# A change to a kernel

A Trainium2 kernel in raw Bass. Each change is traced through the code before it is run; then its result is given, and at the end why.

## The inputs

From the reference program:

~~~python
D_MODEL = 1024
BATCH = 1
SEQ = 512
DEPTH = 1
DEC_BATCH = 1
DEC_SEQ = 64
PAST_LEN = 512
CHUNK = 64
EPS = 1e-6
MIX_W = D_MODEL
SSD_W = MIX_W // 2
S5_W = MIX_W - SSD_W
SSD_HEAD_DIM = 64
SSD_HEADS = SSD_W // SSD_HEAD_DIM
SSD_GROUPS = 2
SSD_STATE = 128
CONV_K = 4
CONV_CH = SSD_W + 2 * SSD_GROUPS * SSD_STATE
S5_GROUP_CH = 16
S5_GROUPS = S5_W // S5_GROUP_CH
S5_STATE = 64
N_PROJ = SSD_W + CONV_CH + SSD_HEADS + S5_W
MEM_LEN = 256
X_HEADS = 4
X_HEAD_DIM = D_MODEL // X_HEADS
N_EXPERT_GROUPS = 4
EXPERTS_PER_GROUP = 8
N_EXPERTS = N_EXPERT_GROUPS * EXPERTS_PER_GROUP
TOP_K_INNER = 2
EXPERT_FF = 256
kernel_name = "hymba_ssd_s5_memxattn_hmoe_stream_step"
~~~

The reference program's inputs, by name, type and shape:

~~~text
x_prompt: float32 [1, 512, 1024]
x_sample: float32 [1, 64, 1024]
cache_conv: float32 [1, 1, 3, 1024]
state_ssd: float32 [1, 1, 8, 64, 128]
state_s5_re: float32 [1, 1, 32, 64]
state_s5_im: float32 [1, 1, 32, 64]
cache_mem_k: float32 [1, 1, 256, 4, 256]
cache_mem_v: float32 [1, 1, 256, 4, 256]
mem_prompt: float32 [1, 256, 1024]
norm_mix: float32 [1, 1024]
w_in: float32 [1, 1024, 2056]
conv_w: float32 [1, 4, 1024]
conv_b: float32 [1, 1024]
dt_bias: float32 [1, 8]
a_log: float32 [1, 8]
d_skip: float32 [1, 8]
ssd_norm: float32 [1, 512]
s5_a_re: float32 [1, 32, 64]
s5_a_im: float32 [1, 32, 64]
s5_log_dt: float32 [1, 32]
s5_b_re: float32 [1, 32, 64, 16]
s5_b_im: float32 [1, 32, 64, 16]
s5_c_re: float32 [1, 32, 16, 64]
s5_c_im: float32 [1, 32, 16, 64]
s5_d: float32 [1, 32, 16]
s5_w_glu: float32 [1, 512, 512]
w_out: float32 [1, 1024, 1024]
norm_x: float32 [1, 1024]
norm_mem: float32 [1, 1024]
w_q: float32 [1, 1024, 1024]
w_k: float32 [1, 1024, 1024]
w_v: float32 [1, 1024, 1024]
w_o: float32 [1, 1024, 1024]
norm_ffn: float32 [1, 1024]
w_router_group: float32 [1, 1024, 4]
b_router_group: float32 [1, 4]
w_router_expert: float32 [1, 1024, 4, 8]
b_router_expert: float32 [1, 4, 8]
w_gate: float32 [1, 32, 1024, 256]
w_up: float32 [1, 32, 1024, 256]
w_down: float32 [1, 32, 256, 1024]
norm_final: float32 [1024]
~~~

## The kernel

This version passes the check below. Parts that the changes do not touch are left out, as marked.

~~~python
from contextlib import ExitStack
import concourse.bass as bass
from concourse import mybir
ALU = mybir.AluOpType
ACT = mybir.ActivationFunctionType
AX = mybir.AxisListType
F32 = mybir.dt.float32
I32 = mybir.dt.int32
U32 = mybir.dt.uint32
P = 128
D = 1024
KD = D // P
NP, NS = 512, 64
T = NP + NS
TOK = [(0, 128), (128, 128), (256, 128), (384, 128), (512, 64)]
NT = len(TOK)
HALF = T // 2
EPS = 1e-6
SSD_W, S5_W = 512, 512
HEADS, HD, NST = 8, 64, 128
CONV_K, CONV_CH = 4, 1024
N_PROJ = 2056
COL_Z, COL_XBC, COL_DT, COL_U = 0, 512, 1536, 1544
GRP, GC, SN = 32, 16, 64
Q8 = 8
NJ = T // Q8
PAIRS = GRP // 2
SUP = NJ // 8
MEM, XH, XD = 256, 4, 256
NG, EG, NE, FF = 4, 8, 32, 256
CW = 256
SLOTS = 6
CONV_COLS = 3 + NP + 3 + NS
# ... lines 34 to 40 stand in the diff
PASSES = -(-T // CAP)
SETS = 5
BODY = 4
SKIP = float(1 << 12)
FAR = -1e30
O_STEP = NT + 2
Q_FILL = {0: [(4, 0), (5, 0)], 1: [(6, 0)], 2: [(7, 0)], 3: [(4, 1)], 4: [(5, 1)], 5: [(6, 1)], 6: [(7, 1)]}
LATE = [4, 0, 1, 2, 3]
BY_PE = [2, 3]
Q_FIRST = [(m, h) for m in range(4) for h in range(2)][1:]
TWO_PI = 6.283185307179586
PI_A, PI_B, PI_C = 6.28125, 0.0019350051879882812, 3.0199159819e-07
MAGIC = 12582912.0
AS_GIVEN = ["x_prompt", "x_sample", "cache_mem_v", "norm_x", "norm_ffn", "norm_final", "w_gate", "w_up", "w_down"]
RETURNED = [("y_prompt", (1, NP, D)), ("y_sample", (1, NS, D)), ("conv", (P, 48)), ("ssd", (2, P, HEADS * HD)),
            ("s5", (P, 64)), ("mem_k", (P, KD * MEM)), ("mem_v", (MEM, D))]
def plan_psum():
    plan = []
    def add(stage, who, *index):
        plan.append((stage, index, who))
    add("u", "dve", 0, 0)
    add("u", "dve", 1, 0)
    add("xss", "act", 0)
    add("u", "dve", 2, 0)
    add("xss", "act", 1)
    add("u", "dve", 3, 0)
    for m in range(4):
        add("u", "dve", m, 1)
    for m in range(4):
        for h in range(2):
            add("z", "act", m, h)
    for b in range(8):
        add("wT", "dve" if b % 2 else "act", b)
    for b in range(8):
        add("v", "dve", b)
    add("dtf", "act")
    add("tap", "act")
    add("dt", "dve")
    for m in range(8):
        for h in range(2):
            add("xbc", "act", m, h)
    for i in range(5):
        if i < 4:
            for g2 in range(2):
                add("y", "act", i, g2)
        if i >= 1:
            for h in range(2):
                add("yT", "dve", i - 1, h)
    for m in range(4):
        for h in range(2):
            add("glu", "act", m, h)
    add("mss", "act")
    def prep(c):
        add("tot", "act", c)
        add("cs", "act", c)
        for hg in range(2):
            add("seg", "act", c, hg)
        add("cb", "dve", c)
        add("xs", "dve", c)
        add("bt", "act", c)
    prep(0)
    for c in range(NT):
        if c + 1 < NT:
            prep(c + 1)
        if c > 0:
            add("yoff", "dve", c)
        add("ydiag", "dve", c)
        add("state", "dve", c)
        if c < 4:
            add("v_mem", "act", c, 0)
            add("v_mem", "act", c, 1)
    for c in range(2):
        add("k_mem", "act", c, 0)
        add("k_mem", "act", c, 1)
    add("ssq", "dve")
    add("k_mem", "act", 2, 0)
    add("k_mem", "act", 2, 1)
    add("rbc", "dve", 0)
    add("rbc", "dve", 1)
    add("k_mem", "act", 3, 0)
# ... lines 121 to 167 left out
def build(nc, a, o):
# ... lines 169 to 178 left out
    with ExitStack() as ctx:
# ... lines 180 to 309 left out
        before = passing.take(NT, NE)
# ... lines 311 to 395 left out
        gx_copied, gy_copied = sem("gather_index_copied"), sem("scatter_index_copied")
# ... lines 397 to 401 left out
        yo_act, yo_dve = sem("rows_by_act"), sem("rows_by_dve")
# ... lines 403 to 477 left out
        def _(sp):
# ... lines 479 to 573 left out
            def rows_scattered(p):
                first = p * (LAST + 1)
                for b in range(2):
                    sp.wait_ge(scattered[b], 16 * (first + LAST + 1) - 16 * b)
                    sp.sem_inc(rows_seen, 1)
# ... lines 579 to 605 left out
        def _(pool):
# ... lines 607 to 654 left out
                if c >= 2:
                    wait_filled(pool, "state", c - 2)
                pool.tensor_tensor(XDE[b][0:L], XDT[b][0:L],
                                   expo[0:L, b, 0:HEADS].unsqueeze(2).to_broadcast([L, HEADS, HD]), ALU.mult)\
                    .then_inc(xde_ready, 1)
            pool.wait_ge(da_ready, 1)
            wait_filled(pool, "xbc", 7, 1)
            spread_decays(1)
            wait_filled(pool, "y", 3, 1)
            spread_decays(0)
            pool.wait_ge(conv_done, 8)
            skip_product(0)
            skip_product(1)
            for c in range(NT):
                decayed_inputs(c)
                if c + 2 < NT:
                    spread_decays(c + 2)
                    skip_product(c + 2)
            for turn_ in range(DEAL):
                step(pool.iota(iot[:, turn_:CAP:DEAL], [[1, CAP // DEAL]], base=turn_ * (CAP // DEAL),
                               channel_multiplier=0))
            step(pool.iota(iot[:, CAP:CAP + NT], [[P, NT]], base=0, channel_multiplier=1))
            step(pool.iota(iot[:, CAP + NT:CAP + 2 * NT], [[2 * P, NT]], base=0, channel_multiplier=2))
            pool.iota(iot[:, CAP + 2 * NT:], [[-1, NE]], base=NE, channel_multiplier=0).then_inc(iota_ready, 1)
            wait_filled(pool, "pv", 2 * NT - 1)
            for b in range(2):
                pool.memset(xg[b][0:XS], 0.0).then_inc(xg_zero, 1)
            pool.wait_ge(xg_zero, 2)
            pool.wait_ge(f_stored[2], 16)
            pool.memset(last_rows, 0.0).then_inc(last_zeroed, 1)
            for i in range(3):
                pool.wait_ge(f_stored[i], 16 * len(range(i, NT, 3)))
            def gather(n, i, p, reused=True):
                b, N = n % 2, NE * p + 2 * i + n
                if reused:
                    pool.wait_ge(turned_x, N - 1)
                    pool.wait_ge(xT_dve, N - 1)
                    pool.sem_inc(waits_done, 1)
                    pool.tensor_copy(cur_x[0:CAP, b:b + 1], idx_x[0:CAP, bass.ds(2 * i + n, 1)]).then_inc(gx_copied, 1)
                    pool.wait_ge(gx_copied, (NE - 2) * p + 2 * i + (n - 1))
                    pool.sem_inc(waits_done, 1)
                    rows_now = cur_x[0:CAP, b:b + 1]
                else:
                    rows_now = idx_x[0:CAP, n:n + 1]
                pool.indirect_dma_start(
                    out=xg[b][0:CAP], out_offset=None, in_=xf_dram[:, :],
                    in_offset=bass.IndirectOffsetOnAxis(ap=rows_now, axis=0),
                    bounds_check=T - 1, oob_is_err=False).then_inc(gathered[b], 16)
            def scatter(n, i, p, reused=True):
                b, N = n % 2, NE * p + 2 * i + n
                if reused:
                    pool.wait_ge(scattered[b], 16 * (NE // 2) * p + 16 * i + 16 * (n // 2) - fewer(b, p))
                    pool.sem_inc(waits_done, 1)
                pool.tensor_copy(cur_y[0:CAP, b:b + 1], idx_y[0:CAP, bass.ds(2 * i + n, 1)]).then_inc(gy_copied, 1)
                pool.wait_ge(gy_copied, N + 1)
                pool.wait_ge(yo_act, N + 2)
                pool.wait_ge(yo_dve, N + 2)
                pool.sem_inc(waits_done, 1)
                pool.indirect_dma_start(
                    out=y2_dram[:, :], out_offset=bass.IndirectOffsetOnAxis(ap=cur_y[0:CAP, b:b + 1], axis=0),
                    in_=yo[b][0:CAP], in_offset=None,
                    bounds_check=2 * T - 1, oob_is_err=False).then_inc(scattered[b], 16)
            def pool_pass(p):
                again = not isinstance(p, int)
                pool.wait_ge(idx_ready, p + 1)
                pool.sem_inc(waits_done, 1)
                for n in range(3):
                    gather(n, 0, p, reused=n >= 2)
                if not again:
                    pool.wait_ge(last_zeroed, 1)
                    pool.indirect_dma_start(
                        out=y2_dram[:, :], out_offset=bass.IndirectOffsetOnAxis(ap=idx_y[0:CAP, NE - 1:NE], axis=0),
                        in_=last_rows, in_offset=None,
                        bounds_check=2 * T - 1, oob_is_err=False).then_inc(zeros_scattered, 16)
                for n in range(3):
                    gather(n + 3, 0, p)
                    scatter(n, 0, p, reused=again or n >= 2)
                with pool.Fori(0, (NE - 6) // 2) as i:
                    for n in range(3, 5):
                        gather(n + 3, i, p)
# ... lines 735 to 740 stand in the diff
            pool_pass(0)
            overflow_passes(pool, pool_pass)
        @block.tensor
        def _(pe):
            def claim(*key):
                j = job[key]
                if j >= 8:
                    who, m = rank[j - 8]
                    pe.wait_ge(emptied[who], m)
                return banks[j % 8]
            def turn(out, in_):
                m = in_.shape[0]
                return pe.transpose(out, in_, ident[0:m, 0:m])
            def turn_rows(stage, t, first, L):
                for h in range(2):
                    ps = claim(stage, t, h)
                    if h == 0:
                        pe.wait_ge(normed, first + t + 1)
                    for k in range(4):
                        kk = 4 * h + k
                        m = turn(ps[:, P * k:P * k + L], rows[0:L, t % 3, P * kk:P * (kk + 1)])
                    m.then_inc(filled, 1)
            pe.wait_ge(ident_ready, 1)
            def project_half(stage, c, mt, h, x, await_k=None):
                ps = claim(stage, mt, h)
                for k in range(KD):
                    if await_k is not None:
                        await_k(k)
                    m = pe.matmul(ps[:, 0:HALF], slot(c)[:, k, P * (mt % 2):P * (mt % 2 + 1)],
                                  x[:, k, HALF * h:HALF * (h + 1)], start=(k == 0), stop=(k == KD - 1))
                m.then_inc(filled, 1)
            def project(stage, first_chunk, m0, m1, x):
                for mt in range(m0, m1):
                    c = first_chunk + mt // 2
                    wait_chunk(pe, c)
                    for h in range(2):
                        project_half(stage, c, mt, h, x)
            def x_squares_total(h):
                ps = claim("xss", h)
                pe.wait_ge(x_summed, h + 1)
                pe.matmul(ps[:, 0:HALF], ones[:, :], squares[h][:, 0, :], start=True, stop=True).then_inc(filled, 1)
            def gained_ready(h, k):
                if k == 0:
                    pe.wait_ge(gained_dve, 4 * (h + 1))
                if k == 4:
                    pe.wait_ge(gained_act, 4 * (h + 1))
            def project_u(mt, h):
                if (mt, h) == (0, 0):
                    pe.wait_ge(u_first_loaded, 16)
                else:
                    wait_chunk(pe, CH_U + mt // 2)
                ps = claim("u", mt, h)
                for k in range(KD):
                    if mt == 0:
                        gained_ready(h, k)
                    m = pe.matmul(ps[:, 0:HALF], slot(CH_U + mt // 2)[:, k, P * (mt % 2):P * (mt % 2 + 1)],
                                  gained[h][:, k, :], start=(k == 0), stop=(k == KD - 1))
                m.then_inc(filled, 1)
            project_u(0, 0)
            project_u(1, 0)
            pe.wait_ge(ones_ready, 1)
            x_squares_total(0)
            project_u(2, 0)
            x_squares_total(1)
            project_u(3, 0)
            for mt in range(4):
                project_u(mt, 1)
            pe.wait_ge(consts, 1)
            def x_normed_ready(h):
                return lambda k: pe.wait_ge(x_normed, 8 * h + k + 1)
            wait_chunk(pe, CH_Z)
            for h in range(2):
                project_half("z", CH_Z, 0, h, xT, x_normed_ready(h))
            project("z", CH_Z, 1, 4, xT)
            for b in range(8):
                ps = claim("wT", b)
                if b == 0:
                    pe.wait_ge(R_ready, 1)
                for i in range(4):
                    q, ri = 2 * b + i // 2, i % 2
# ... lines 821 to 1175 left out
            pe.matmul(ps[:, 0:NE], ones[:, :], before[:, NT - 1, :], start=True, stop=False)
            for k in range(2):
                m = pe.matmul(ps[:, 0:NE], ones[0:NS, :], ind[0:NS, NT - 1, k, :], start=False, stop=(k == 1))
            m.then_inc(filled, 1)
            for who in ("act", "dve"):
                pe.wait_ge(emptied[who], count[who])
            def turn_x(pp, b):
                pe.wait_ge(gathered[b], 16 * pp + 16)
                for k in range(4):
                    m = turn(banks[b][:, CAP * k:CAP * (k + 1)], xg[b][0:CAP, 4 + k::KD])
                m.then_inc(turned_x, 1)
            def turn_first(pp, p):
                turn_x(pp, 0)
                for k in range(4):
                    m = turn(banks[1][:, CAP * k:CAP * (k + 1)], xg[0][0:CAP, k::KD])
                m.then_inc(first_turned, 1)
            def gate_up(N, n, i, p, reused=True):
                s, b = set_of(n), n % 2
                gate, up = [w.rearrange("p (k n) -> p k n", k=KD) for w in WSET[s][0:2]]
                pe.wait_ge(xT_act, N + 1)
                pe.wait_ge(xT_dve, N + 1)
                if reused:
                    pe.wait_ge(hid_ready, N)
                for part, (w, done) in enumerate(((gate, gate_done), (up, gu_done))):
                    wait_expert_chunk(pe, part, n, i, p)
                    for j in range(2):
                        for k in range(KD):
                            for half in range(2):
                                cols = slice(HD * half, HD * (half + 1))
                                m = pe.matmul(banks[2 + part][cols, CAP * j:CAP * (j + 1)], w[:, k, j::2][:, cols],
                                              xgT[b][:, k, 0:CAP], start=(k == 0), stop=(k == KD - 1))
                    m.then_inc(done, 1)
            def down_rows(N, n, i, p, reused=True):
                s, b = set_of(n), n % 2
                down = WSET[s][2]
                pe.wait_ge(hid_ready, N + 1)
                wait_expert_chunk(pe, 2, n, i, p)
                if reused:
                    pe.wait_ge(yo_act, N)
                    pe.wait_ge(yo_dve, N)
                for r in range(3):
                    for j in range(2):
                        for blk, quarter in [(0, r), (1, r), (2, r), (r, 3)]:
                            m = pe.matmul(down_block(b, blk, quarter), hid[b][:, j, DB * blk:min(CAP, DB * (blk + 1))],
                                          down[:, D * j + CW * quarter:D * j + CW * (quarter + 1)],
                                          start=(j == 0), stop=(j == 1))
                    if r > 0:
                        m.then_inc(dn_done, 1)
            def pe_pass(p):
                again = not isinstance(p, int)
                N0 = NE * p
                if again:
                    pe.wait_ge(oh_ready, p + NT)
                    for t in range(NT):
                        m = slot_table(banks[0], t)
                    m.then_inc(slots_filled, 1)
                pe.wait_ge(idx_ready, p + 1)
                turn_first(N0 // 2 if not again else p * (NE // 2), p)
                gate_up(N0, 0, 0, p, reused=again)
                turn_x(p * (NE // 2), 1)
                if not again:
                    pe.wait_ge(last_chosen, 1)
                    for t, (t0, L) in enumerate(TOK):
                        m = turn(banks[6 + t // 4][0:CAP, t0 % 512:t0 % 512 + L], last_oh[0:L, t, :])
                    m.then_inc(last_turned, 1)
                down_rows(N0, 0, 0, p, reused=again)
                if not again:
                    pe.wait_ge(last_copied, 2)
                gate_up(N0 + 1, 1, 0, p)
                turns = (NE - 4) // BODY
                with pe.Fori(0, turns) as i:
                    for n in range(2, 2 + BODY):
                        turn_x(p * (NE // 2) + i * (BODY // 2) + n // 2, n % 2)
                        if n == 2:
                            down_rows(N0 + i * BODY + 1, BODY + 1, i - 1, p)
                        else:
                            down_rows(N0 + i * BODY + (n - 1), n - 1, i, p)
                        gate_up(N0 + i * BODY + n, n, i, p)
                for n in range(NE - 2, NE):
                    turn_x(p * (NE // 2) + n // 2, n % 2)
# ... lines 1256 to 1266 stand in the diff
                for h in range(2):
                    if n == 4 and h == 0:
                        pe.wait_ge(mix_read, 2)
                    ps, cols = banks[(2 * n + h) % 8], slice(512 * h, 512 * (h + 1))
                    m = pe.matmul(ps[0:L, :], last_mix[:, t0:t0 + L], last_rows[:, cols], start=True, stop=not gated)
                    if gated:
                        if h == 0:
                            pe.wait_ge(y2_loaded[t], 16)
                        for k in range(2):
                            m = pe.matmul(ps[0:L, :], diag[:, k, t, :], y2[t][:, k, cols], start=False, stop=(k == 1))
                    m.then_inc(y2_mixed, 1)
        @block.scalar
        def _(act):
            act.dma_start(s5p[:, :, :].rearrange("p k q -> p (k q)"), a["s5_cols"]).then_inc(par_loaded, 16)
            act.dma_start(cols[:, :], a["cols"]).then_inc(cols_loaded, 16)
            act.dma_start(s5d[:, :], a["s5_d"]).then_inc(par_loaded, 16)
            def copy_out(dst, src, *key, scale=1.0, func=ACT.Copy):
                act.activation(dst, src, func, scale=scale).then_inc(emptied["act"], 1)
            def rstd(n):
                L = norm_len(n)
                act.wait_ge(ms_ready, n + 1)
                act.activation(stat[0:L, n, 16:17], stat[0:L, n, 15:16], ACT.Sqrt).then_inc(rstd_ready, 1)
            def turned(stage, t, dst, t0, L):
                for h in range(2):
                    ps = wait_filled(act, stage, t, h)
                    copy_out(dst[:, 4 * h:4 * h + 4, t0:t0 + L], ps[:, :].rearrange("p (k l) -> p k l", k=4)[:, :, 0:L])
            asks = [0]
            def small(out, in_, func, scale=1.0, last=True):
                if last:
                    asks[0] += 1
                act.activation(out, in_, func, scale=scale).then_inc(small_done, 1)
            def square_x(h):
                for k0 in (0, 4):
                    act.wait_ge(xT_loaded[2 * h + k0 // 4], 16)
                    act.activation(squares[h][:, k0:k0 + 4, :], xT[:, k0:k0 + 4, HALF * h:HALF * (h + 1)], ACT.Square)\
                        .then_inc(x_squared, 1)
            def gain_x(h):
                act.wait_ge(xT_loaded[2 * h + 1], 16)
                for k in range(4, 8):
                    act.activation(gained[h][:, k, :], xT[:, k, HALF * h:HALF * (h + 1)], ACT.Copy,
                                   scale=vecT[:, k, 9:10]).then_inc(gained_act, 1)
            def root(dst, src):
                act.activation(dst, src, ACT.Sqrt, scale=1.0 / D, bias=eps_col[:, :]).then_inc(emptied["act"], 1)
            act.wait_ge(small_ask, 1)
            small(s5s[:, 0, :], s5p[:, 2, :], ACT.Exp)
            act.wait_ge(cols_loaded, 16)
            gain_x(0)
            act.wait_ge(small_ask, 2)
            small(s5s[:, 3, :], s5s[:, 1, :], ACT.Exp)
            square_x(0)
            act.wait_ge(small_ask, 3)
            act.activation(s5s[:, 8, :], s5s[:, 7, :], ACT.Sin)
            small(s5s[:, 9, :], s5s[:, 7, :], ACT.Sin, scale=0.5)
            gain_x(1)
            square_x(1)
            act.wait_ge(s5_loaded, 16 * S5_LOADS)
            act.activation(c_t[:, 1], c_t[:, 0], ACT.Copy, scale=-1.0).then_inc(c_ready, 1)
            act.activation(c_t[:, 2], c_t[:, 2], ACT.Copy, scale=-1.0).then_inc(c_ready, 1)
            act.wait_ge(ident_ready, 1)
            for h in range(2):
                ps = wait_filled(act, "xss", h)
                root(x_rms[:, h, :], ps[:, 0:HALF])
            wait_emptied(act, "u", 3, 1)
            for k in range(Q8 // 2, Q8):
                regroup_u(act, k)
            for mt in range(4):
                for h in range(2):
                    ps = wait_filled(act, "z", mt, h)
                    copy_out(mix[:, mt, HALF * h:HALF * (h + 1)], ps[:, 0:HALF], func=ACT.Silu)
            for b in range(0, 8, 2):
                ps = wait_filled(act, "wT", b)
                copy_out(WT[:, 2 * b:2 * b + 2].rearrange("p q r n -> p (q r n)"), ps[:, :])
            ps = wait_filled(act, "dtf")
            for t, (t0, L) in enumerate(TOK):
                p0, c0 = 32 * (t % 4), P * (t // 4)
                m = act.activation(dtT[:, t0:t0 + L], ps[p0:p0 + HEADS, c0:c0 + L], ACT.Copy)
            m.then_inc(emptied["act"], 1)
            ps = wait_filled(act, "tap")
            for part in range(4):
                m = act.activation(tap[0:32, 4 * part:4 * part + 4, :].rearrange("p k c -> p (k c)"),
# ... lines 1347 to 1518 left out
            def act_expert(pp, b, last=False, reused=True, first_pass=False, less=0):
# ... lines 1520 to 1537 left out
                act.activation(out[0:CAP, 0:512], banks[4 + 2 * b][0:CAP, :], ACT.Copy).then_inc(yo_act, 1)
            def act_pass(p):
                first = p * (LAST + 1)
                again = not isinstance(p, int)
                copy_x(first, 0)
                less = 16 if again else 0
                for b in range(2):
                    act_expert(first, b, reused=again, first_pass=not again, less=less)
# ... lines 1546 to 1548 left out
                for b in range(2):
                    act_expert(first + LAST, b, last=(b == 1), first_pass=not again, less=less)
            act.sem_inc(yo_act, 1)
# ... lines 1552 to 1562 left out
        def _(dve):
# ... lines 1564 to 2068 left out
            def dve_rows(n, i, p, reused=True):
# ... lines 2070 to 2078 left out
                dve.tensor_copy(out[0:CAP, 2 * CW:3 * CW], banks[5 + 2 * b][0:CAP, 0:CW]).then_inc(yo_dve, 1)
# ... lines 2080 to 2105 left out
            def dve_pass(p):
                first = p * (LAST + 1)
                again = not isinstance(p, int)
                if again:
# ... lines 2110 to 2120 left out
                if not again:
                    x.then_inc(idx_ready, 1)
                y = dve.tensor_scalar(idx_y[0:CAP, :], table[0:CAP, NE:2 * NE], SKIP, None, ALU.add)
                if again:
# ... lines 2125 to 2129 left out
                for n in range(2):
                    turn_half(n + 1, 0, p, 0, reused=again or n > 0)
                    if n == 0 and not again:
# ... lines 2133 to 2135 left out
                    dve_rows(n, 0, p, reused=again)
# ... lines 2137 to 2149 left out
            dve.sem_inc(yo_dve, 1)
# ... lines 2151 to 2255 left out
~~~

## The check

Each version is built for the chip and then run in the instruction-level simulator with its race detector on. The run must end, and the outputs must be finite and agree with the reference within bounds. A version can fail by a data race, a semaphore race, a deadlock, NaN or inf, wrong values, a read of memory that it has not written, or a refusal by the build. The simulator fills memory that was never written with NaN and refuses most reads of bytes that still belong to an earlier tile.

## Change 1, to the kernel above

~~~diff
--- before.py
+++ after.py
@@ -34,7 +34,7 @@
 CONV_OUT = CONV_COLS - 3
 SAMPLE_COL = NP + 3
 XC = [0, 128, 256, 384, SAMPLE_COL]
-CAP = 80
+CAP = 65
 DEAL = 5 if CAP % 5 == 0 else 4
 DB = 32
 XS = 96
@@ -735,6 +735,8 @@
                         scatter(n, i, p)
                 for n in range(NE - 3, NE if again else NE - 1):
                     scatter(n, 0, p)
+                if not again:
+                    pool.sem_inc(gy_copied, 1)
                 for b in range(2):
                     pool.wait_ge(scattered[b], 16 * (NE // 2) * p + 16 * (NE // 2) - 16 * b)
                 pool.sem_inc(pass_done, 1)
@@ -1256,11 +1258,11 @@
                     down_rows(N0 + n - 1, n - 1, 0, p)
                     gate_up(N0 + n, n, 0, p)
                 down_rows(N0 + NE - 1, NE - 1, 0, p)
+                pe.wait_ge(yo_act, N0 + (NE + 1))
+                pe.wait_ge(yo_dve, N0 + (NE + 1))
             pe_pass(0)
             overflow_passes(pe, pe_pass)
             pe.wait_ge(diag_ready, 2)
-            pe.wait_ge(yo_act, NE + 1)
-            pe.wait_ge(yo_dve, NE + 1)
             for n, t in enumerate(LATE):
                 t0, L = TOK[t]
                 gated = t in BY_PE
~~~

### Trace

1. Hunks in order.
   - `CAP = 80` becomes `CAP = 65`. It touches `DEAL`, `PASSES`, the `iot` columns, the row counts of `xg`, `yo`, `cur_x`, `cur_y` and `last_oh`, the column spans in banks 0 to 3, and the row spans of banks 4 to 7.
   - `pool.sem_inc(gy_copied, 1)` is added at the end of the scatters, in pass 0 only.
   - The PE waits on `yo_act` and `yo_dve` move from after all passes to the end of each pass, with `N0 + (NE + 1)` as the value.

2. Constants. 65 % 5 = 0, so `DEAL` stays 5. `PASSES` = ceil(576/65) = 9; it was ceil(576/80) = 8. Does the iota still fill every column? `iot[:, turn_:CAP:DEAL]` has 13 columns for each `turn_` from 0 to 4, with pattern `[1, CAP // DEAL]` = 13 and bases 0, 13, 26, 39, 52. That gives 65 distinct slots, 0 to 64. The later columns start at `CAP`, so no gap opens.

3. PSUM shapes. `turn_x` writes `banks[b][:, CAP * k:CAP * (k + 1)]` for k = 0..3: 260 fp32, 1040 bytes of a 2 KiB bank. `gate_up` writes 130 columns. Each output stays in one bank, and offsets of 65 words are aligned to 4 bytes. The Trainium skill asks alignment to the element size, which holds for these fp32 operands.

4. `down_rows` splits the rows by `DB = 32`: columns 0:32, 32:64, and `hid[b][:, j, 64:min(65, 96)]`, one column. Is an empty or illegal block produced? No: M is 1, where it was 16. The exact rows come from `down_block`, which is left out, as are the copies of quarter 3; a partial third block already existed at 80. The printed copies read `[0:CAP]`, which is 0:65, the rows that blocks 0 to 2 name. Whether the left-out quarter copies trim by `CAP` cannot be seen.

5. Gathers. `xg[b][0:XS]` is zeroed over 96 partitions, more than the 65 written, and `turn` uses `ident[0:65, 0:65]`. Nothing unwritten is read there. The `last_oh` transposes write `banks[6 + t // 4][0:65, ...]`, and `last_rows` is zeroed whole before its first use.

6. A smaller `CAP` makes overflow passes more likely, so the counts across passes matter. Pass 0 scatters n = 0..2; the loop runs (32 - 6)//2 = 13 trips for 3..28; the tail is `range(NE - 3, NE - 1)`, 29 and 30. That is 31 copies on `gy_copied`. Pass 1, n = 0, has N = 32 and waits for `N + 1` = 33. Without the addition the count would be 31 + 1 = 32, a hang. With it, 31 + 1 + 1 = 33. Pass 1 makes 32 copies, ending at 64; pass 2 first waits for 65. The counts close.

7. Can the added increment meet a wait early? The last scatter of pass 0, N = 30, waits for `gy_copied` at 31 before its DMA, on the same queue and before the `sem_inc`. All 31 copies have therefore landed, and the added increment is the only one that makes 32. At 33 the new copy is the only remaining source. No ambiguity exists.

8. `gx_copied`: gathers 0 and 1 make no copy in any pass, so there are 30 per pass, matching `(NE - 2) * p`. `scattered[1]` gets 15 scatters in pass 0, and the end wait `256 - 16 * b` is 240; for p = 1 it is 496, again 16 short of 512. These agree. `fewer` is left out.

9. The moved waits. Scatter N waits `yo_act` at `N + 2`, and `down_rows` waits N before reusing a pair used two experts earlier, which fits one initial increment plus one per expert. `act.sem_inc(yo_act, 1)` and `dve.sem_inc(yo_dve, 1)` supply it. The end of pass 0 asks for 33 = 32 + 1, which expert 31's copies give; they need the `dn_done` already issued by `down_rows(N0 + NE - 1, ...)`. Pass 1 asks for 65. No cycle appears.

10. Were the removed waits protecting the late mixing into `banks[(2 * n + h) % 8]`? After any pass the new wait has drained banks 4 to 7 through that pass's last expert. The former constant 33 would have been stale after an overflow pass. Banks 0 to 3 were last read to produce `hid`, which `hid_ready` covers.

11. Weighing. No printed line gives a fault. The riskiest access is the final PE write over banks 4 to 7 after overflow, closed by `pe.wait_ge(yo_act, N0 + (NE + 1))` and its `yo_dve` twin. What remains is the left-out handling of the one-row third block and the left-out overflow code. The forecast is a pass.

Verdict before the run: it passes the check (chance of passing: 75 in 100).

### Result

The version passed the check.

## Why change 1 passed

A near version failed with a data race:

~~~text
PsumBankConflict: PSUM bank conflict (core 0): PE WRITE(bank6) and the earlier Activation READ(bank6) both use PSUM bank 6, partitions 0-31, and nothing orders them: the earlier instruction is Activation instruction #1730 and engine PE is only synchronized with Activation instructions through #1727.
Prior Instruction I-5822 : ACT Activation out=[dt.float32@region_r_set+3072:[[4096, 65], [1, 512]]] in=[dt.float32@bank6_set:[[512, 65], [1, 512]], 0, 1, 0] func=ActivationFunctionType.Copy  update:S[rows_by_act]++1
[cut]
~~~

From that version to this one:

~~~diff
--- before.py
+++ after.py
@@ -1259,9 +1259,9 @@
                     gate_up(N0 + n, n, 0, p)
                 down_rows(N0 + NE - 1, NE - 1, 0, p)
+                pe.wait_ge(yo_act, N0 + (NE + 1))
+                pe.wait_ge(yo_dve, N0 + (NE + 1))
             pe_pass(0)
             overflow_passes(pe, pe_pass)
             pe.wait_ge(diag_ready, 2)
-            pe.wait_ge(yo_act, NE + 1)
-            pe.wait_ge(yo_dve, NE + 1)
             for n, t in enumerate(LATE):
                 t0, L = TOK[t]
~~~

The most fragile place is the handover from the expert passes to the `LATE` loop, where PE writes `banks[(2 * n + h) % 8]` over banks that ACT and DVE have just read.

Every expert adds one to `yo_act`, on top of the single `act.sem_inc(yo_act, 1)`. Pass 0 therefore ends at 33 and the next pass at 65. The near version waited once, after `overflow_passes`, for `NE + 1` = 33. Once an overflow pass has run, that value is already met and orders nothing about the newest copies. Inside the pass, the `yo_act` and `yo_dve` waits of `down_rows` for the last expert ask only for `N0 + 31`, which covers copies through expert 29 of that pass.

The message fits. The ACT Copy reads 65 rows of bank 6 and updates `rows_by_act`. Since `banks[4 + 2 * b]` is bank 6 for b = 1, it is an odd expert's copy, likely expert 31's. The PE side is cut; it is likely the `LATE` write at n = 3, h = 0. In this version `pe.wait_ge(yo_act, N0 + (NE + 1))` and the `yo_dve` line scale with the pass and close it.

The deciding rule, stated by the message and the Trainium skill's PSUM page, is that two engines' accesses to one bank and quadrant must be ordered.

On a chip. No chip run of this version is shown, and a pass in the simulator leaves that open.

The trace in hindsight. The forecast was right. Step 10 decided it: it saw that 33 is stale after an overflow pass, and step 9 gave the correct 33 and 65.

Step 10 is false in "Banks 0 to 3 were last read to produce `hid`". Only banks 2 and 3, written by `gate_up`, feed `hid`. Banks 0 and 1 hold the transposed inputs, and `pe.wait_ge(xT_act, N + 1)` with its `xT_dve` twin covers their copies. Step 1 is wrong to list `last_oh` among the row counts: `last_oh[0:L, t, :]` has token rows, and `CAP` is the width that its transpose turns into rows `[0:CAP]`.

The counts in steps 2, 6 and 8 recount correctly: 65 slots, 31 copies, 240 and 496. Step 4 left the trimming of quarter 3 open, and step 11 the overflow code; the pass settles both for the simulator on this input. No run at `CAP = 65` without the added `gy_copied` increment is shown.

To carry over. When a smaller capacity can cause extra passes, check that each wait guarding PSUM reuse after the passes, if every pass adds to its semaphore, scales with the pass number, since a constant from pass 0 is already met later.
